# A change to a kernel

A Trainium2 kernel in raw Bass. Each change is traced through the code before it is run; then its result is given, and at the end why.

## The inputs

From the reference program:

~~~python
D_MODEL = 1024
BATCH = 1
SEQ = 256
DEPTH = 2
N_MIXERS = 3
D_FF = 2816
RMS_EPS = 1e-6
S5_WIDTH = D_MODEL
S5_GROUP = 16
S5_GROUPS = S5_WIDTH // S5_GROUP
S5_STATE = 64
S5_CHUNK = 128
S5_DT_MIN = 1e-3
S5_DT_MAX = 1e-1
SB_HEAD_DIM = 64
SB_HEADS = D_MODEL // SB_HEAD_DIM
SB_BLOCK = 128
LRU_WIDTH = D_MODEL
LRU_BLOCK_WIDTH = 256
LRU_BLOCKS = LRU_WIDTH // LRU_BLOCK_WIDTH
LRU_CONV = 4
LRU_C = 8.0
N_S5 = len(range(0, DEPTH, N_MIXERS))
N_SB = len(range(1, DEPTH, N_MIXERS))
N_LRU = len(range(2, DEPTH, N_MIXERS))
kernel_name = "hybrid_s5_stickbreak_rglru_macaron"
~~~

The reference program's inputs, by name, type and shape:

~~~text
x: float32 [1, 256, 1024]
ffn1_norm: float32 [2, 1024]
ffn1_w_in: float32 [2, 1024, 5632]
ffn1_w_out: float32 [2, 2816, 1024]
mix_norm: float32 [2, 1024]
ffn2_norm: float32 [2, 1024]
ffn2_w_in: float32 [2, 1024, 5632]
ffn2_w_out: float32 [2, 2816, 1024]
final_norm: float32 [1024]
s5_w_in: float32 [1, 1024, 1024]
s5_lam_re: float32 [1, 64, 64]
s5_lam_im: float32 [1, 64, 64]
s5_log_dt: float32 [1, 64]
s5_b_re: float32 [1, 64, 64, 16]
s5_b_im: float32 [1, 64, 64, 16]
s5_c_re: float32 [1, 64, 16, 64]
s5_c_im: float32 [1, 64, 16, 64]
s5_d: float32 [1, 1024]
s5_w_out: float32 [1, 1024, 2048]
sb_w_qkv: float32 [1, 1024, 3072]
sb_w_out: float32 [1, 1024, 1024]
lru_w_in: float32 [0, 1024, 2048]
lru_conv_w: float32 [0, 4, 1024]
lru_conv_b: float32 [0, 1024]
lru_w_a: float32 [0, 4, 256, 256]
lru_b_a: float32 [0, 4, 256]
lru_w_x: float32 [0, 4, 256, 256]
lru_b_x: float32 [0, 4, 256]
lru_lambda: float32 [0, 1024]
lru_w_out: float32 [0, 1024, 1024]
~~~

## The kernel

This version passes the check below. Parts that the changes do not touch are left out, as marked.

~~~python
import math
from contextlib import ExitStack
import concourse.bass as bass
from concourse import mybir
F32, F32R, BF16, I32 = mybir.dt.float32, mybir.dt.float32r, mybir.dt.bfloat16, mybir.dt.int32
ALU = mybir.AluOpType
ACT = mybir.ActivationFunctionType
P = 128
SEQ = 256
D = 1024
DF = 2816
KB = D // P
# ... lines 13 to 22 left out
FFN_BASE += [ATT_BASE + 4 * KB]
UNITS = FFN_BASE[3] + FFN_UNITS
BODY = 4
PREP_TURNS = range(2, NF)
AHEAD = (ATT_BASE + 3 * KB + 4, ATT_BASE + 3 * KB + 5)
TURNS = (NF - 2) // BODY
WIDE_TURNS = BODY * TURNS
# ... lines 30 to 36 stand in the diff
CH = 2 * GROUP
STEPS = 4
CHUNKS = SEQ // STEPS
QUARTERS = 4
# ... lines 41 to 47 stand in the diff
assert 2 ** len(ROTATIONS) == CHUNKS
HEAD = 64
NEG = -1e30
TWO_PI = 2 * math.pi
C1 = 6.28125
C2 = 2029 / 1048576
C3 = TWO_PI - C1 - C2
# ... lines 55 to 62 left out
def trunk(nc, x_in, gains, last_gain, wstream, lam_re, lam_im, log_dt, b_re, b_im, c_re, c_im, skip, b_turned,
          out):
    with ExitStack() as ctx:
        def sb(name, shape, dt=F32):
            return ctx.enter_context(nc.sbuf_tensor(name, shape, dt))
        def sem(name):
            return ctx.enter_context(nc.semaphore(name))
# ... lines 70 to 94 left out
        with nc.sbuf_tensor("s5_memory", [P, 26 * 1024], F32) as arena:
# ... lines 96 to 100 left out
        in_t = [arena[:, 16384 + 2048 * r:18432 + 2048 * r] for r in range(2)]
        powers_t = [arena[:, 20480 + 2048 * r:22528 + 2048 * r] for r in range(2)]
# ... lines 103 to 111 left out
        dense = [arena[:, 4096 + 2048 * k:6144 + 2048 * k].rearrange("p (a j h) -> p a j h", a=PAIRS, j=STEPS)
                 for k in range(2)]
        powers = arena[:, 2048:2560].rearrange("p (w j r a) -> p w j r a", w=2, j=STEPS, r=2)
        pool_par = arena[:, 2560:2816].rearrange("p (k w r a) -> p k w r a", k=2, w=2, r=2)
        skip_diag = ssq[:, 0:BLOCKS * CH].rearrange("p (k c) -> p k c", k=BLOCKS)
        rot = arena[:, 16384:20480].rearrange("p (r a c) -> p r a c", r=2, a=PAIRS)
# ... lines 118 to 161 left out
        sum_ready, rstd_ready = sem("sum_ready"), sem("rstd_ready")
        root_ready = sem("root_ready")
        acc_ready = sem("acc_ready")
        gu_scaled, silu_ready, h_ready = sem("gu_scaled"), sem("silu_ready"), sem("h_ready")
        low_copied, gu_summed = sem("low_copied"), sem("gu_summed")
        hhi_ready, hlo_ready = sem("hhi_ready"), sem("hlo_ready")
        const_ready, eps_ready = sem("const_ready"), sem("eps_ready")
        par_ready, par_act, par_dve = sem("par_ready"), sem("par_act"), sem("par_dve")
        powers_ready, dense_ready, padded = sem("powers_ready"), sem("dense_ready"), sem("padded")
        powers_turned, powers_copied = sem("powers_turned"), sem("powers_copied")
        powers_stored, powers_loaded, inputs_loaded = sem("powers_stored"), sem("powers_loaded"), sem("inputs_loaded")
        c_negated, c_zero_ready, in_dense_ready = sem("c_negated"), sem("c_zero_ready"), sem("in_dense_ready")
        now_cleared, now_dense, in_now_ready = sem("now_cleared"), sem("now_dense"), sem("in_now_ready")
        out_cleared, rot_half = sem("out_cleared"), sem("rot_half")
        mask_cleared, mask_ready, in_padded, kernels_done = sem("mask_cleared"), sem("mask_ready"), sem("in_padded"), sem("kernels_done")
        toep_act, toep_dve = sem("toep_act"), sem("toep_dve")
        rot_started, rot_ready, decay_ready = sem("rot_started"), sem("rot_ready"), sem("decay_ready")
        u_copied, u_moved, turned_back = sem("u_copied"), sem("u_moved"), sem("turned_back")
        rotated, unrotated, state_cleared = sem("rotated"), sem("unrotated"), sem("state_cleared")
        zeroed, skip_ready, own_done = sem("zeroed"), sem("skip_ready"), sem("own_done")
        u_ready, inflow_done, inflow_read = sem("u_ready"), sem("inflow_done"), sem("inflow_read")
# ... lines 183 to 200 left out
        def z_of(q):
            return u[:, QP * q:QP * (q + 1), :].rearrange("p a c -> p (a c)").rearrange(
                "p (j i h) -> p j i h", j=STEPS, i=4)
        def turned_z(q):
            return acc[:, q, :].rearrange("p (j t c) -> p t c j", j=STEPS, t=2)
# ... lines 206 to 211 left out
        def toep_block(half, a, j):
            src = mx[CH * a:CH * (a + 1), half, :].rearrange("p (k s) -> p k s", k=4)[:, :, 0:P - CH * j]
            dst = toep.rearrange("p (k a) s -> p k a s", a=4)[CH * j:CH * (j + 1), 4 * half:4 * half + 4, a, CH * j:P]
# ... lines 215 to 221 left out
                return ahead_hi[:, AHEAD.index(unit), :], ahead_lo[:, AHEAD.index(unit), :]
            return w_hi[:, unit % RING, :], w_lo[:, unit % RING, :]
        def h_slot(m):
            return (h_hi[:, m, :], h_lo[:, m, :]) if m < 2 else (g_hi[:, KB - 1, :], g_lo[:, KB - 1, :])
        def h_tile(n, f):
            if n in KEPT:
                return h_kept[:, f, 0, :], h_kept[:, f, 1, :]
# ... lines 229 to 235 stand in the diff
        @block.sync
        def _(sp):
            def load(unit, s, turn):
                if turn is not None:
                    sp.wait_ge(lo_ready, turn)
                sp.dma_start(raw[:, s, :], wstream[unit] if isinstance(unit, int)
                             else wstream[bass.ds(unit, 1)].rearrange("a p n -> (a p) n")).then_inc(raw_in[s], 16)
            def load_x(h):
                sp.dma_start(x[:, 2 * h:2 * h + 2, :], x_in[:, 2 * h:2 * h + 2, :]).then_inc(x_loaded[h], 16)
            for h in range(2):
                half = slice(D // 2 * h, D // 2 * (h + 1))
                for unit in range(2):
                    if h or not unit:
                        sp.dma_start(raw[:, unit, half], wstream[unit][:, half]).then_inc(
# ... lines 250 to 252 left out
            for dst, src in ((par[:, 0, :], lam_re), (par[:, 1, :], lam_im),
                             (par[0:STATE, 2, :], log_dt[0:1, :].broadcast_to([STATE, PAIRS])),
                             (par[STATE:P, 2, :], log_dt[1:2, :].broadcast_to([STATE, PAIRS]))):
                sp.dma_start(dst, src).then_inc(steps_loaded, 16)
            for unit in range(RAW, 2 * RAW):
                load(unit, unit - RAW, unit - RAW + 1)
            for dst, src in ((b_raw[:, 0], b_re), (b_raw[:, 1], b_im), (c_raw[:, 0], c_re), (c_raw[:, 1], c_im),
                             (skip_col[:, :], skip)):
                sp.dma_start(dst, src).then_inc(s5_loaded, 16)
            def store_powers():
# ... lines 263 to 281 stand in the diff
                if unit in INPUTS_READ:
                    read_inputs(*divmod(INPUTS_READ.index(unit), STEPS))
                if unit == POWERS_STORED:
                    store_powers()
                if unit in POWERS_READ:
                    read_powers(*divmod(POWERS_READ.index(unit), STEPS))
            with sp.Fori(spread, turns) as i:
                for s in range(RAW):
# ... lines 290 to 292 left out
            sp.dma_start(gain_row[:, :, :].rearrange("p h c -> p (h c)"),
                         last_gain[0:1, :].broadcast_to([P, D])).then_inc(row_loaded, 16)
            for t in range(2):
                for ready, half in ((odd_ready, 1), (even_ready, 0))[:2 - t]:
                    sp.wait_ge(ready, t + 1)
                    sp.dma_start(out[P * t:P * (t + 1), 512 * half:512 * (half + 1)],
                                 x_tok[:, 2 * t + half, :]).then_inc(stored, 16)
            sp.wait_ge(stored, 16 * 4)
        @block.scalar
        def _(act):
            def split_hi(unit, s_raw, s_ring, known=None):
# ... lines 304 to 306 left out
                elif unit >= RING and unit not in AHEAD:
# ... lines 308 to 328 left out
            def root_by_steps(n):
                act.wait_ge(sum_ready, n + 1)
                for j in range(STEPS):
                    rows = slice(CH * j, CH * (j + 1))
                    last = act.activation(rstd_step[rows, :],
                                          mx[rows, 1, 0:SEQ].rearrange("p (c j) -> p c j", j=STEPS)[:, :, j],
                                          ACT.Sqrt, scale=1.0 / D, bias=eps[rows, :])
# ... lines 336 to 408 left out
            def ffn_loop(n, first, last):
                with act.Fori(first, last) as i:
# ... lines 411 to 458 left out
            def read_powers():
                act.wait_ge(powers_turned, 1)
                act.activation(powers_rows, mx[:, 0, 0:2 * P], ACT.Copy).then_inc(powers_copied, 1)
            def group_rows():
                act.wait_ge(const_ready, 1)
                act.wait_ge(mask_cleared, 1)
                for g2 in range(2):
                    act.activation(powers_rows[:, 64 * g2:64 * (g2 + 1)].rearrange("p (j h) -> p j h", j=STEPS),
                                   ident.rearrange("p (j g h) -> p j g h", j=STEPS, g=2)[:, :, g2, :], ACT.Square,
                                   accum_out=group_mask[:, g2:g2 + 1]).then_inc(mask_ready, 1)
                    act.wait_ge(mask_ready, g2 + 1)
            def group_half(k):
                return slice(STATE * k, STATE * (k + 1)), slice(GROUP * k, GROUP * (k + 1))
            def pad_zero(r):
                act.wait_ge(c_negated, 1)
                for g2 in range(2):
                    rows, cols = group_half(g2)
                    act.activation(c_zero[rows, r, :, cols], c_raw[rows, r], ACT.Copy).then_inc(c_zero_ready, 1)
            def pad_out(k):
                r, g2, half = k // 4, k // 2 % 2, k % 2
                act.wait_ge(dense_ready, r + 1)
                act.wait_ge(out_cleared, 1)
                rows, cols = group_half(g2)
                pairs = slice(PAIRS // 2 * half, PAIRS // 2 * (half + 1))
                dst = state_out.rearrange("p r a (j c) -> p r a j c", j=STEPS)
                act.activation(dst[rows, r, pairs, :, cols], dense[r][rows, pairs], ACT.Copy).then_inc(padded, 1)
            def pad_now(r):
                act.wait_ge(now_cleared, 1)
                act.wait_ge(now_dense, r + 1)
                for g2 in range(2):
                    rows, cols = group_half(g2)
                    act.activation(in_now[rows, r, :, cols], in_dense[rows, r], ACT.Copy).then_inc(in_now_ready, 1)
            def pad_in(k):
                r, g2, half = k // 4, k // 2 % 2, k % 2
                if k == 0:
                    act.wait_ge(in_dense_ready, 2)
                    act.wait_ge(mask_ready, 2)
                    act.wait_ge(kernels_done, 2)
                elif k == 4:
                    act.wait_ge(powers_stored, 16 * 4)
                    act.wait_ge(rot_half, 1)
                src = powers_t[r].rearrange("p (a s) -> p a s", a=PAIRS)
                pairs = slice(PAIRS // 2 * half, PAIRS // 2 * (half + 1))
                act.activation(state_in[r][:, pairs, STATE * g2:STATE * (g2 + 1)], src[:, pairs, :], ACT.Copy,
                               scale=group_mask[:, g2:g2 + 1]).then_inc(in_padded, 1)
            def prep_copies(f, late):
                if f in (3, 4) and not late:
                    pad_zero(f - 3)
                if f in OUT_PAD_TURNS:
                    k = 4 * (OUT_PAD_TURNS.index(f) // 2) + 2 * (OUT_PAD_TURNS.index(f) % 2) + late
                    pad_out(k)
                if f == NOW_TURN and late or f == NOW_TURN + 1 and not late:
                    pad_now(f - NOW_TURN)
                for k in IN_PADS.get(f, ((), ()))[late]:
                    pad_in(k)
            def read_kernels(half, rows):
                act.wait_ge(zeroed, 1)
                act.wait_ge(kernels_done, half + 1)
                for a in rows:
                    for j in range(STEPS):
                        last = act.activation(*toep_block(half, a, j), ACT.Copy)
                last.then_inc(toep_act, 1)
            def prep_turn(f):
# ... lines 522 to 529 left out
                if f == POWERS_TURNED:
                    read_powers()
                prep_copies(f, 0)
                if f == DECAY_TURN:
                    act.wait_ge(rot_started, 1)
                    act.wait_ge(in_padded, 4)
                    act.activation(rho[:, :, 1:CHUNKS], par[:, 19, :].unsqueeze(2).broadcast_to(
                        [P, PAIRS, CHUNKS - 1]), ACT.Copy).then_inc(decay_ready, 1)
                if KERNEL_TURN < f <= KERNEL_TURN + 2:
                    read_kernels(f - KERNEL_TURN - 1, range(0, 2))
# ... lines 540 to 542 left out
                if KERNEL_TURN < f <= KERNEL_TURN + 2:
                    read_kernels(f - KERNEL_TURN - 1, range(2, 3))
                prep_copies(f, 1)
                split_after(g0 + 2)
            def s5_mixer():
                b = S5_BASE
                def inputs(q):
                    act.wait_ge(unit_done, b + 2 * q + 2)
                    if q == 0:
                        act.wait_ge(rot_ready, 1)
                    if q >= 2:
                        act.wait_ge(u_moved, q - 1)
                    act.activation(own_u[:, q % 2].rearrange("p t (j c) -> p t c j", j=STEPS),
                                   acc[:, q, :].rearrange("p (t c j) -> p t c j", t=2, j=STEPS),
# ... lines 557 to 570 left out
                def gelu(q):
                    act.wait_ge(y_done, q + 1)
                    act.activation(z_of(q), acc[:, q, :].rearrange("p (i j h) -> p j i h", i=4, j=STEPS),
                                   ACT.Gelu_apprx_tanh).then_inc(z_ready, 1)
                def round_z(q):
                    act.wait_ge(z_turned, q + 1)
                    act.activation(m_hi[:, 2 * q:2 * q + 2, :].rearrange("p t (c j) -> p t c j", j=STEPS),
                                   turned_z(q), ACT.Copy).then_inc(m_hi_ready, 2)
                def low_z(q):
                    act.wait_ge(z_reduced, q + 1)
                    act.activation(m_lo[:, 2 * q:2 * q + 2, :].rearrange("p t (c j) -> p t c j", j=STEPS),
# ... lines 582 to 687 left out
            for h in range(2):
                half = slice(D // 2 * h, D // 2 * (h + 1))
# ... lines 690 to 728 left out
        def _(dve):
            count = [0]
            def step(ins):
                count[0] += 1
                ins.then_inc(dve_step, 1)
                dve.wait_ge(dve_step, count[0])
            def split_lo(n):
                dve.wait_ge(hi_ready, n + 1)
                hi, lo = weights(n)
                dve.tensor_tensor(lo, raw[:, n % RAW, :], hi.bitcast(F32), ALU.subtract).then_inc(lo_ready, 1)
# ... lines 739 to 741 left out
            def scale_gu(m, wait_units, bank=None):
# ... lines 743 to 745 left out
                dve.tensor_tensor(tmp[:, m, 0:2, :], bank.rearrange("p (r t) -> p r t", r=2),
                                  rstd[:, :].unsqueeze(1).broadcast_to([P, 2, SEQ]), ALU.mult).then_inc(gu_scaled, 1)
# ... lines 748 to 751 left out
            def hidden_low(m, n_f, slot):
# ... lines 753 to 755 left out
                dve.tensor_tensor(lo, tmp[:, m, 3, :], hi.bitcast(F32), ALU.subtract).then_inc(hlo_ready, 1)
# ... lines 757 to 775 left out
            def sum_gu(m, n_wide, n_f):
                dve.wait_ge(low_copied, n_wide)
                dve.tensor_tensor(tmp[:, m, 0:2, :], (mx, gu)[m][:, :, 0:SEQ], tmp[:, m, 2:4, :],
                                  ALU.add).then_inc(gu_summed, 1)
                dve.wait_ge(gu_summed, n_wide)
                dve.tensor_tensor(tmp[:, m, 0:2, :], tmp[:, m, 0:2, :],
                                  rstd[:, :].unsqueeze(1).broadcast_to([P, 2, SEQ]), ALU.mult).then_inc(gu_scaled, 1)
            def ffn_turn(n, i):
                base = FFN_BASE[n]
                for m in range(BODY):
                    g0 = gate_unit(base, 2 + m)
                    f1 = BODY * i + (NF * n + 2 + m + 1)
                    for k in (-1, 0, 1):
# ... lines 789 to 791 left out
                        elif k == 1 and not last_turn(m, i):
                            sum_gu(m % 2, BODY * i + (WIDE_TURNS * (n - 1) + m + 1), f1)
                        n0 = g0 + k + RING
                        if not isinstance(i, int) or n0 + 3 * BODY * i < UNITS:
                            dve.wait_ge(hi_ready, 3 * BODY * i + (n0 + 1))
                            dve.tensor_tensor(w_lo[:, n0 % RING, :], raw[:, n0 % RAW, :],
                                              w_hi[:, n0 % RING, :].bitcast(F32),
                                              ALU.subtract).then_inc(lo_ready, 1)
# ... lines 800 to 809 left out
            def kept_update(n, d):
                if d < 4:
                    dve.wait_ge(unit_done, FFN_BASE[n] + EARLY_HALF[-1] + 1)
                elif d < KB - 1:
# ... lines 814 to 817 left out
                step(dve.scalar_tensor_tensor(x[:, d, :], bank[:, 0:SEQ], 0.5, x[:, d, :], ALU.mult, ALU.add))
                dve.scalar_tensor_tensor(x[:, d, :], bank[:, SEQ:2 * SEQ], 0.5, x[:, d, :], ALU.mult,
                                         ALU.add).then_inc(x_ready, 1)
# ... lines 821 to 841 left out
            def ffn_loop(n, first, last):
                with dve.Fori(first, last) as i:
# ... lines 844 to 849 left out
            def low_part(n, d):
                dve.wait_ge(ghi_ready, KB * n + d + 1)
                dve.scalar_tensor_tensor(g_lo[:, d, :], x[:, d, :], gain[:, n, d:d + 1], g_hi[:, d, :].bitcast(F32),
                                         ALU.mult, ALU.subtract).then_inc(g_ready, 1)
            def ffn_update(n, bank):
# ... lines 855 to 859 left out
                dve.scalar_tensor_tensor(two, acc[:, bank, :], 0.5, two, ALU.mult, ALU.add).then_inc(x_ready, 2)
# ... lines 861 to 870 left out
            def out_product(k):
                r, part = k // 3, k % 3
                mine = dense[r]
                other = (dense[1], spare.rearrange("p (a j h) -> p a j h", a=PAIRS, j=STEPS))[r]
                each = lambda x_: x_.unsqueeze(2).broadcast_to([P, PAIRS, STEPS, GROUP])
                power = lambda i: powers[:, 1, :, i, :].rearrange("p j a -> p a j").unsqueeze(3).broadcast_to(
                    [P, PAIRS, STEPS, GROUP])
                if part == 0:
# ... lines 879 to 882 left out
                elif part == 1:
                    if k == 1:
                        dve.wait_ge(c_negated, 1)
                    step(dve.tensor_tensor(other, each(c_raw[:, 1 - r]), power(1), ALU.mult))
                else:
                    dve.tensor_tensor(mine, mine, other, (ALU.add, ALU.subtract)[r]).then_inc(dense_ready, 1)
            def in_product(k):
# ... lines 890 to 900 stand in the diff
                elif k == 3:
                    step(dve.tensor_tensor(powers_t[1], powers_t[1], in_t[0], ALU.mult))
                elif k == 4:
                    dve.tensor_tensor(powers_t[1], powers_t[1], powers_t[0], ALU.add).then_inc(in_dense_ready, 1)
# ... lines 905 to 922 stand in the diff
                for j in range(STEPS):
                    last = dve.tensor_copy(*toep_block(half, 3, j))
                last.then_inc(toep_dve, 1)
            def prep_turn(f):
                g0 = gate_unit(FFN_BASE[0], f)
                if f == NF - 1:
                    scale_gu(f % 2, g0 + 1)
                    split_after(g0 - 1)
                    hidden(f % 2, f + 1, 2)
                    split_after(g0)
                    split_after(g0 + 1)
                    return
                split_after(g0 - 1)
                split_after(g0)
                if 0 <= f - FIRST_PRODUCT < 6:
# ... lines 938 to 959 stand in the diff
                    if p > 1:
                        dve.wait_ge(sq_added, 3 * n + p - 1)
                    dve.tensor_tensor(ssq[:, :], ssq[:, :], two_squares(p), ALU.add).then_inc(sq_added, 1)
            def root_by_steps(n):
                dve.wait_ge(root_ready, n + 1)
                dve.reciprocal(rstd_step[:, :], rstd_step[:, :]).then_inc(rstd_ready, 1)
                dve.wait_ge(rstd_ready, n + 1)
            def s5_scale_u(q):
# ... lines 968 to 970 left out
                dve.tensor_tensor(u[:, QP * q:QP * (q + 1), :], acc[:, q, :].rearrange("p (a c) -> p a c", a=QP),
                                  rstd_step[:, :].unsqueeze(1).broadcast_to([P, QP, CHUNKS]),
                                  ALU.mult).then_inc(u_ready, 1)
            def tables(q):
                both = rot[:, :, QP * q:QP * (q + 1), :].rearrange("p r a c -> p r (a c)")
                return both, both[:, 0, :], both[:, 1, :]
            def s5_scan(q):
# ... lines 978 to 991 left out
                dve.tensor_tensor(mod[:, 0, :], mod[:, 0, :], mod[:, 1, :], ALU.add).then_inc(turned_back, 1)
                dve.wait_ge(inflow_read, q + 1)
                dve.tensor_tensor(mod[:, 3, :], mod[:, 3, :], mod[:, 2, :], ALU.subtract).then_inc(turned_back, 1)
                for r in range(2):
                    dve.wait_ge(turned_back, 2 * q + r + 1)
                    dve.tensor_tensor_scan(mod[:, 1 + r, :], decay, mod[:, 3 * r, :], 0.0, ALU.mult,
                                           ALU.add).then_inc(v_scanned, 1)
            def s5_state(q):
# ... lines 1000 to 1007 left out
                dve.tensor_tensor(real[:, :, 1:CHUNKS], each(0), each(3), ALU.subtract)
# ... lines 1009 to 1013 left out
                dve.tensor_tensor(state_im[:, q % 2, :, 1:CHUNKS], each(1), each(2), ALU.add).then_inc(state_ready, 1)
            def s5_low(q):
                dve.wait_ge(m_hi_ready, 2 * q + 2)
                m = (t[:, 2 * q:2 * q + 2, :].rearrange("p t (c j) -> p t c j", j=STEPS) for t in (m_lo, m_hi))
                lo, hi = m
                for t in range(2):
                    last = dve.tensor_tensor(lo[:, t], turned_z(q)[:, t], hi[:, t].bitcast(F32), ALU.subtract)
                last.then_inc(m_ready, 2)
            def s5_mixer():
# ... lines 1023 to 1046 left out
                for cb in range(KB):
# ... lines 1048 to 1054 left out
                    dve.tensor_tensor(x[:, cb, :], x[:, cb, :], tmp[:, cb % 2, 3, :], ALU.add).then_inc(x_ready, 1)
# ... lines 1056 to 1059 left out
            def attention():
# ... lines 1061 to 1074 left out
                def softplus(cb):
                    dve.wait_ge(ln_ready, cb + 1)
                    step(dve.scalar_tensor_tensor(sp_[:, :, :], z_banks(cb), 0.0, az[:, cb % 2], ALU.max, ALU.add))
# ... lines 1078 to 1080 left out
                    dve.tensor_tensor(sp_lo[:, :, :], sp_[:, :, :], sp_hi[:, :, :].bitcast(F32),
                                      ALU.subtract).then_inc(sp_ready, 1)
                def low_o(cb):
                    dve.wait_ge(m_hi_ready, KB + cb + 1)
                    dve.tensor_tensor(m_lo[:, cb, :], acc[:, cb % 2, 0:SEQ], m_hi[:, cb, :].bitcast(F32),
                                      ALU.subtract).then_inc(m_ready, 1)
# ... lines 1087 to 1106 left out
                for cb in range(KB):
                    dve.wait_ge(unit_done, b + 3 * KB + cb + 1)
                    dve.tensor_tensor(x[:, cb, :], x[:, cb, :], out_bank(cb), ALU.add).then_inc(x_ready, 1)
# ... lines 1110 to 1116 left out
            for h in range(2):
                half = slice(D // 2 * h, D // 2 * (h + 1))
                for unit in range(2):
                    dve.wait_ge(hi_ready if h else half_hi, unit + 1)
                    dve.tensor_tensor(w_lo[:, unit, half], raw[:, unit, half], w_hi[:, unit, half].bitcast(F32),
                                      ALU.subtract).then_inc(lo_ready if h else half_lo, 1)
# ... lines 1123 to 1150 left out
            def updated(bank):
# ... lines 1152 to 1155 left out
                dve.scalar_tensor_tensor(y_tok[:, bank, :], acc[:, bank, :], 0.5, x_tok[:, bank, :], ALU.mult,
                                         ALU.add).then_inc(tok_ready, 1)
# ... lines 1158 to 1161 left out
            def first_sum(t):
                dve.wait_ge(tok_squared, 2 * t + 1)
                dve.tensor_scalar(bias_tok[:, t:t + 1], sum_tok[:, 2 * t:2 * t + 1], 1.0 / D, EPS, ALU.mult,
                                  ALU.add).then_inc(bias_ready, 1)
# ... lines 1166 to 1189 left out
        def _(pe):
            def three(dst, unit_slot, cols, hi, lo, start, stop, check=False):
                if isinstance(unit_slot, int):
                    unit_slot = w_hi[:, unit_slot, :], w_lo[:, unit_slot, :]
                a, b_ = unit_slot[0][:, cols], unit_slot[1][:, cols]
# ... lines 1195 to 1197 left out
            def column_unit(dst, s, kbs=range(KB)):
                for kb in kbs:
                    last = three(dst, s, slice(P * kb, P * kb + P), g_hi[:, kb, :], g_lo[:, kb, :],
# ... lines 1201 to 1211 left out
            def two_units(bank, n, ready, first, hi, lo, kbs=range(KB)):
                for kb in kbs:
                    if kb == 0:
                        pe.wait_ge(lo_ready, n + 2)
                    pe.wait_ge(ready, first + kb + 1)
                    for r in range(2):
                        mm = three(bank[:, SEQ * r:SEQ * (r + 1)], (n + r) % RING, slice(P * kb, P * kb + P),
# ... lines 1219 to 1221 left out
            def down_block(d, s, m, first=False, stop=False):
                hi, lo = h_slot(m)
                return three(acc[:, d // 2, SEQ * (d % 2):SEQ * (d % 2 + 1)], s, slice(P * d, P * d + P),
                             hi, lo, first, stop, check=True)
            def token_block(bank, s, m, first=False, stop=False):
                hi, lo = h_slot(m)
                tokens, cols = slice(P * (bank // 2), P * (bank // 2 + 1)), slice(512 * (bank % 2), 512 * (bank % 2 + 1))
                pe.matmul(acc[:, bank, :], hi[:, tokens], w_hi[:, s, cols], start=first, stop=False,
                          skip_group_check=True)
                pe.matmul(acc[:, bank, :], hi[:, tokens], w_lo[:, s, cols], start=False, stop=False,
                          skip_group_check=True)
                return pe.matmul(acc[:, bank, :], lo[:, tokens], w_hi[:, s, cols], start=False, stop=stop,
# ... lines 1234 to 1276 left out
            def down_unit(n, s, m, first=False):
                if n == 3:
                    for bank in range(4):
                        mm = token_block(bank, s, m, first=first)
                    mm.then_inc(unit_done, 1)
                    return
                for d in range(KB):
                    mm = down_block(d, s, m, first=first and d % 2 == 0)
# ... lines 1285 to 1290 left out
            def first_squares(p):
# ... lines 1292 to 1297 left out
                if p == KB // 2 - 1:
                    pe.sem_inc(sq_added, 1)
# ... lines 1300 to 1307 left out
            def ffn_first(n, norm_index):
# ... lines 1309 to 1319 left out
                else:
                    for pair in range(KB // 2):
                        for r in range(2):
                            pe.wait_ge(lo_ready if pair >= 2 else half_lo, r + 1)
                            for kb in (2 * pair, 2 * pair + 1):
                                pe.wait_ge(g_ready, kb + 1)
                                mm = three(gu[:, 0, SEQ * r:SEQ * (r + 1)], r, slice(P * kb, P * kb + P),
# ... lines 1327 to 1333 left out
            def ffn_second(n):
# ... lines 1335 to 1352 left out
                down_unit(n, (g + 2) % RING, 0, first=True)
            def ffn_turn(n, i):
                base = FFN_BASE[n]
                for m in range(BODY):
# ... lines 1357 to 1369 left out
                    elif not last_turn(m + 1, i):
# ... lines 1371 to 1373 left out
            def ffn_loop(n, first, last):
                with pe.Fori(first, last) as i:
                    ffn_turn(n, i)
                ffn_turn(n, last)
            def ffn_tail(n):
# ... lines 1379 to 1382 left out
                for bank, k in order:
# ... lines 1384 to 1393 left out
                    elif k == 1:
# ... lines 1395 to 1402 left out
            def kernels(half, part):
# ... lines 1404 to 1409 left out
                for k in range(4 * half + 2 * part, 4 * half + 2 * part + 2):
                    at = P * (k % 4)
                    for r in range(2):
                        for a in range(4):
                            pe.matmul(mx[CH * a:CH * (a + 1), half, at:at + CH], in_now[:, r, 4 * k + a, :],
                                      c_zero[:, r, 4 * k + a, :], start=k % 4 == 0 and r == 0, stop=False,
                                      skip_group_check=True)
                    for r in range(2):
                        for a in range(4):
                            pe.matmul(mx[CH * a:CH * (a + 1), half, at + CH:at + P],
                                      in_now[:, r, 4 * k + a, :], state_out[:, r, 4 * k + a, 0:3 * CH],
                                      start=False, stop=False, skip_group_check=True)
                    for a in range(4):
                        mm = pe.matmul(mx[CH * a:CH * (a + 1), half, at:at + CH], ident[:, CH * a:CH * (a + 1)],
                                       skip_diag[:, k, :], start=False, stop=True, skip_group_check=True)
                if part:
                    mm.then_inc(kernels_done, 1)
            def prep_turn(f):
# ... lines 1428 to 1435 left out
                if f == KERNEL_TURN + 1:
# ... lines 1437 to 1439 left out
                if f == KERNEL_TURN:
                    kernels(0, 0)
                if f == KERNEL_TURN + 1:
# ... lines 1443 to 1449 left out
            def s5_move(q):
                pe.wait_ge(u_copied, q + 1)
                for i in range(4):
                    for j in range(STEPS):
                        dst = acc[CH * j:CH * (j + 1), q, :].rearrange("p (t i c) -> p t i c", t=2, i=4)[:, :, i, :]
                        src = own_u[:, q % 2, :, CHUNKS * j:CHUNKS * (j + 1)]
                        mm = pe.matmul(dst, ident[:, CH * i:CH * (i + 1)], src, start=True, stop=True)
                mm.then_inc(u_moved, 1)
            def s5_inflow(q):
# ... lines 1459 to 1466 left out
                for a in range(QP):
                    for r in range(2):
                        for g2 in range(2):
                            half = slice(STATE * g2, STATE * (g2 + 1))
# ... lines 1471 to 1479 left out
            def y_of(q, a):
                rows = slice(CHUNKS * (a // 4), CHUNKS * (a // 4 + 1))
                return acc[rows, q, P * (a % 4):P * (a % 4 + 1)]
# ... lines 1483 to 1492 left out
            def s5_turn(q):
                pe.wait_ge(z_ready, q + 1)
                zq = u[:, QP * q:QP * (q + 1), :].rearrange("p a c -> p (a c)")
                for j in range(STEPS):
                    mm = pe.transpose(acc[:, q, P * j:P * (j + 1)], zq[:, P * j:P * (j + 1)], ident[:, :])
                mm.then_inc(z_turned, 1)
            def s5_reduce(q):
# ... lines 1500 to 1502 left out
                high = m_hi[:, 2 * q:2 * q + 2, :].rearrange("p t (c j) -> p j t c", j=STEPS)
                zq = u[:, QP * q:QP * (q + 1), :].rearrange("p a c -> p (a c)")
                for j in range(STEPS):
# ... lines 1506 to 1510 left out
            def value_gate(cb, kbs, passes, first=False, last=False, rs=range(2)):
                n = S5_BASE + KB + 2 * cb
                for kb in kbs:
# ... lines 1514 to 1518 left out
                    for r in rs:
                        for p in passes:
                            w_, m_ = (w_lo if p[:2] == "lo" else w_hi), (m_lo if p[3:] == "lo" else m_hi)
                            w = w_[:, (n + r) % RING, P * kb:P * kb + P]
                            mm = pe.matmul(gu[:, cb % 2, SEQ * r:SEQ * (r + 1)], w, m_[:, kb, :],
                                           start=first and kb == kbs[0] and r == 0 and p == passes[0],
# ... lines 1525 to 1527 left out
            def s5_mixer():
# ... lines 1529 to 1562 left out
                value_gate(0, early, ("hi*hi",), first=True)
                value_gate(1, early, ("hi*hi",), first=True)
# ... lines 1565 to 1585 left out
            def output_unit(dst, s):
                for kb in range(KB):
                    mm = three(dst, s, slice(P * kb, P * kb + P), m_hi[:, kb, :], m_lo[:, kb, :],
                               kb == 0, kb == KB - 1)
                mm.then_inc(unit_done, 1)
            def attention():
                b = ATT_BASE
                for kb in range(KB):
# ... lines 1594 to 1596 left out
                    for t in range(2):
                        gh, gl = g_hi[:, kb, P * t:P * (t + 1)], g_lo[:, kb, P * t:P * (t + 1)]
                        for half in range(2):
                            if kb == 0:
                                pe.wait_ge(x_ready, 3 * KB + 2 * t + half + 1)
                            cols = slice(512 * half, 512 * half + 512)
                            dst = acc[:, 2 * t + half, :]
                            pe.matmul(dst, gh, w_hi[:, s, cols], start=kb == 0, stop=False)
                            pe.matmul(dst, gh, w_lo[:, s, cols], start=False, stop=False)
                            mm = pe.matmul(dst, gl, w_hi[:, s, cols], start=False, stop=kb == KB - 1)
# ... lines 1607 to 1620 left out
                def logits(cb):
# ... lines 1622 to 1624 left out
                    elif cb == 1:
# ... lines 1626 to 1629 left out
                    for hh in range(2):
                        rows = slice(HEAD * hh, HEAD * (hh + 1))
                        q_, k_ = qk[rows, cb % 2, 0, :], qk[rows, cb % 2, 1, :]
# ... lines 1633 to 1637 left out
                    for hh in range(2):
                        on_diagonal = z[:, hh, :].rearrange("p (b c) -> p b c", c=P)[:, 0:3:2, :]
                        mm = pe.matmul(on_diagonal, ident_b[:, :], big_b[:, :].unsqueeze(1).broadcast_to([P, 2, P]),
# ... lines 1641 to 1664 left out
                def first_outputs(pair, kbs):
# ... lines 1666 to 1670 left out
                    for kb in kbs:
                        pe.wait_ge(m_ready, KB + kb + 1)
                        for r in range(2):
                            mm = three(out_bank(2 * pair + r), (n + r) % RING, slice(P * kb, P * kb + P),
# ... lines 1675 to 1732 left out
        def _(pool):
            count = [0]
            def step(ins):
                count[0] += 1
                ins.then_inc(pool_step, 1)
                pool.wait_ge(pool_step, count[0])
            def norm(n):
                for p in range(1, KB // 2):
# ... lines 1741 to 1743 left out
                    pool.tensor_tensor(ssq[:, :], ssq[:, :], two_squares(p), ALU.add).then_inc(sq_added, 1)
            def s5_rates():
# ... lines 1746 to 1750 left out
                tt(par[:, 18, :], par[:, 18, :], par[:, 19, :], ALU.add).then_inc(par_ready, 1)
            def s5_half_angles():
# ... lines 1753 to 1762 left out
                pool.tensor_scalar(pr(8), pr(8), -1.0, math.pi / 2, ALU.mult, ALU.add).then_inc(par_ready, 1)
            def s5_powers():
# ... lines 1765 to 1794 left out
                pool.sem_inc(powers_ready, 1)
# ... lines 1796 to 1807 left out
            def s5_skip():
                pool.wait_ge(s5_loaded, 16 * S5_ARRAYS)
                pool.wait_ge(sum_ready, 1)
                for a in range(4):
                    rows = slice(CH * a, CH * (a + 1))
# ... lines 1813 to 1815 left out
                pool.sem_inc(skip_ready, 1)
# ... lines 1817 to 1820 left out
            def s5_now():
# ... lines 1822 to 1824 left out
                for r in range(2):
# ... lines 1826 to 1829 left out
                    pool.tensor_tensor(in_dense[:, r], in_dense[:, r], in_tmp,
                                       (ALU.subtract, ALU.add)[r]).then_inc(now_dense, 1)
                    pool.wait_ge(now_dense, r + 1)
            def s5_tables():
# ... lines 1834 to 1836 left out
                for k in range(SMALL_ROTATIONS):
                    n = 2 ** k
                    t = [rotation_tmp(k)[:, r, :, 0:n] for r in range(2)]
                    re, im = rot[:, 0, :, 0:n], rot[:, 1, :, 0:n]
                    l_re, l_im = (wide(i, n) for i in ROTATIONS[k])
# ... lines 1842 to 1847 left out
                pool.sem_inc(rot_started, 1)
# ... lines 1849 to 1864 left out
            pool.sem_inc(const_ready, 1)
# ... lines 1866 to 1883 left out
            pool.wait_ge(rot_ready, 1)
# ... lines 1885 to 1889 left out
def lay_out(a):
# ... lines 1891 to 1907 left out
    def kept_ffn(w_in, w_out):
# ... lines 1909 to 1913 left out
        for p in range(KEPT_PAIRS):
            rows = w_out[2 * P * p:2 * P * (p + 1)].reshape(2, P, D).transpose(1, 0, 2)
# ... lines 1916 to 1974 left out
~~~

## The check

Each version is built for the chip and then run in the instruction-level simulator with its race detector on. The run must end, and the outputs must be finite and agree with the reference within bounds. A version can fail by a data race, a semaphore race, a deadlock, NaN or inf, wrong values, a read of memory that it has not written, or a refusal by the build. The simulator fills memory that was never written with NaN and refuses most reads of bytes that still belong to an earlier tile.

## Change 1, to the kernel above

~~~diff
--- before.py
+++ after.py
@@ -30,7 +30,8 @@
 assert (NF - 2) % BODY == 0 and (3 * BODY) % RAW == 0 and (3 * BODY) % RING == 0
 STEP_ARRAYS, S5_ARRAYS = 4, 5
 POWERS_TURNED, POWERS_STORED, POWERS_READ, INPUTS_READ = 5, 24, range(25, 33), range(9, 25, 2)
-OUT_PAD_TURNS, NOW_TURN = (6, 7, 9, 10), 14
+READ_COLS = 512
+OUT_PAD_TURNS, NOW_TURN = (6, 7, 9, 10), 13
 IN_PADS = {17: ((0,), (1,)), 18: ((2,), (3, 4)), 19: ((), (5,)), 20: ((6,), (7,))}
 GROUP, STATE = 16, 64
 PAIRS = 32
@@ -41,7 +42,7 @@
 QP = PAIRS // QUARTERS
 PAIR_ORDER = (0, 4, 1, 5, 2, 6, 3, 7)
 BLOCKS = PAIRS // 4
-FIRST_PRODUCT, KERNEL_TURN, FIRST_ROTATED, DECAY_TURN = 3, 15, 16, 19
+FIRST_PRODUCT, KERNEL_TURN, FIRST_ROTATED, LAST_ROTATED, DECAY_TURN = 3, 15, 16, 18, 19
 SMALL_ROTATIONS = 4
 WARM_UP = 12
 ROTATIONS = [(0, 1), (2, 3), (4, 5), (6, 7), (8, 9), (10, 11)]
@@ -229,7 +230,7 @@
             return h_slot(2 if f == NF - 1 else f % 2)
         def last_turn(m, i):
             return isinstance(i, int) and i == TURNS - 1 and m == BODY - 1
-        powers_dram = nc.dram_tensor("powers_dram", (2, STEPS, 2, PAIRS, STATE), F32, kind="Internal").ap()
+        powers_dram = nc.dram_tensor("powers_dram", (STEPS, 2, 2, PAIRS, STATE), F32, kind="Internal").ap()
         block = ctx.enter_context(nc.Block())
         def slot(ring, unit):
             return unit % ring
@@ -263,19 +264,20 @@
                 sp.wait_ge(powers_copied, 1)
                 for k in range(2):
                     for g2 in range(2):
-                        sp.dma_start(powers_dram[g2, 2 * k:2 * k + 2].rearrange("j r a p -> (j r a) p"),
+                        sp.dma_start(powers_dram[2 * k:2 * k + 2, g2],
                                      powers_rows[:, P * k + STATE * g2:P * k + STATE * (g2 + 1)]).then_inc(
                             powers_stored, 16)
-            def read_powers(r, j):
-                if r == 0 and j == 0:
+            def read_powers(r, part):
+                if r == 0 and part == 0:
                     sp.wait_ge(powers_stored, 16 * 4)
-                for g2 in range(2):
-                    first = CH * j + GROUP * g2
-                    sp.dma_start(powers_t[r][first:first + GROUP, :],
-                                 powers_dram[g2, j, r:r + 1].rearrange("r a p -> r (a p)").broadcast_to(
-                                     [GROUP, PAIRS * STATE])).then_inc(powers_loaded, 16)
-            def read_inputs(r, j):
-                sp.dma_start(in_t[r][CH * j:CH * (j + 1), :], b_turned[r]).then_inc(inputs_loaded, 16)
+                cols = slice(READ_COLS * part, READ_COLS * (part + 1))
+                rows = powers_dram[:, :, r].rearrange("j g a p -> (j g) (a p)")[:, cols]
+                sp.dma_start(powers_t[r][:, cols],
+                             rows.unsqueeze(1).broadcast_to([2 * STEPS, GROUP, READ_COLS])).then_inc(powers_loaded, 16)
+            def read_inputs(r, part):
+                cols = slice(READ_COLS * part, READ_COLS * (part + 1))
+                sp.dma_start(in_t[r][:, cols], b_turned[r:r + 1, :, cols].broadcast_to(
+                    [STEPS, CH, READ_COLS])).then_inc(inputs_loaded, 16)
             turns, spread = UNITS // RAW, POWERS_READ[-1] // RAW + 1
             for unit in range(2 * RAW, RAW * spread):
                 load(unit, slot(RAW, unit), unit - RAW + 1)
@@ -890,11 +892,11 @@
                 real = dense[0].rearrange("p a j h -> p (a j h)")
                 if k == 0:
                     dve.wait_ge(inputs_loaded, 16 * 2 * STEPS)
-                    dve.wait_ge(powers_loaded, 16 * 2 * STEPS)
+                    dve.wait_ge(powers_loaded, 16 * STEPS)
                     dve.wait_ge(padded, 4)
                     dve.tensor_tensor(real, powers_t[0], in_t[0], ALU.mult)
                 elif k == 1:
-                    dve.wait_ge(powers_loaded, 16 * 4 * STEPS)
+                    dve.wait_ge(powers_loaded, 16 * 2 * STEPS)
                     dve.tensor_tensor(spare, powers_t[1], in_t[1], ALU.mult)
                 elif k == 2:
                     step(dve.tensor_tensor(powers_t[0], powers_t[0], in_t[1], ALU.mult))
@@ -905,18 +907,25 @@
                 else:
                     dve.wait_ge(in_dense_ready, 1)
                     dve.tensor_tensor(powers_t[0], real, spare, ALU.subtract).then_inc(in_dense_ready, 1)
-            def s5_rotation(k, r):
+            def s5_rotation(k, r, part):
                 n = 2 ** k
                 t = [rotation_tmp(k)[:, i, :, 0:n] for i in range(2)]
-                re, im = rot[:, 0, :, 0:n], rot[:, 1, :, 0:n]
+                parts = rot[:, 0, :, 0:n], rot[:, 1, :, 0:n]
                 l_re, l_im = (par[:, i, :].unsqueeze(2).broadcast_to([P, PAIRS, n]) for i in ROTATIONS[k])
-                if r == 0:
-                    dve.tensor_tensor(t[0], re, l_re, ALU.mult)
-                    step(dve.tensor_tensor(t[1], im, l_im, ALU.mult))
+                if part == 0:
+                    dve.tensor_tensor(t[0], parts[r], l_re, ALU.mult)
+                elif part == 1:
+                    step(dve.tensor_tensor(t[1], parts[1 - r], l_im, ALU.mult))
                 else:
-                    dve.tensor_tensor(t[0], im, l_re, ALU.mult)
-                    step(dve.tensor_tensor(t[1], re, l_im, ALU.mult))
-                step(dve.tensor_tensor(rot[:, r, :, n:2 * n], t[0], t[1], (ALU.subtract, ALU.add)[r]))
+                    step(dve.tensor_tensor(rot[:, r, :, n:2 * n], t[0], t[1], (ALU.subtract, ALU.add)[r]))
+            def last_rotation(f, part):
+                if 0 <= f - LAST_ROTATED < 3:
+                    i = 2 * (f - LAST_ROTATED) + part
+                    if i == 0:
+                        dve.wait_ge(kernels_done, 2)
+                    s5_rotation(SMALL_ROTATIONS + 1, i // 3, i % 3)
+                    if i == 5:
+                        dve.sem_inc(rot_ready, 1)
             def read_kernels(half):
                 dve.wait_ge(zeroed, 1)
                 dve.wait_ge(kernels_done, half + 1)
@@ -938,22 +947,21 @@
                     out_product(f - FIRST_PRODUCT)
                 elif 6 <= f - FIRST_PRODUCT < 12:
                     in_product(f - FIRST_PRODUCT - 6)
+                last_rotation(f, 0)
                 scale_gu(f % 2, g0 + 2)
+                last_rotation(f, 1)
                 if KERNEL_TURN < f <= KERNEL_TURN + 2:
                     read_kernels(f - KERNEL_TURN - 1)
                 hidden_high(f % 2, f + 1)
                 split_after(g0 + 1)
                 hidden_low(f % 2, f + 1, f % 2)
-                if 0 <= f - FIRST_ROTATED < 4:
+                if 0 <= f - FIRST_ROTATED < 2:
                     if f == FIRST_ROTATED:
                         dve.wait_ge(rot_started, 1)
-                    if f == FIRST_ROTATED + 2:
-                        dve.wait_ge(kernels_done, 2)
-                    s5_rotation(SMALL_ROTATIONS + (f - FIRST_ROTATED) // 2, (f - FIRST_ROTATED) % 2)
+                    for part in range(3):
+                        s5_rotation(SMALL_ROTATIONS, f - FIRST_ROTATED, part)
                     if f == FIRST_ROTATED + 1:
                         dve.sem_inc(rot_half, 1)
-                    if f == FIRST_ROTATED + 3:
-                        dve.sem_inc(rot_ready, 1)
             def add_squares(n):
                 for p in range(1, KB // 2):
                     dve.wait_ge(sq_ready, 4 * n + p + 1)
~~~

### Trace

1. Hunks in order.
   - Constants: `READ_COLS = 512` is new; `NOW_TURN` goes from 14 to 13.
   - `LAST_ROTATED = 18` is new.
   - `powers_dram` becomes (STEPS, 2, 2, PAIRS, STATE).
   - SP: the store drops its rearrange. `read_powers` issues one DMA per call instead of two, by column quarter. `read_inputs` issues one DMA per call, by column quarter over all 128 rows. Semaphores are `powers_stored`, `powers_loaded` and `inputs_loaded`.
   - DVE `in_product`: the `powers_loaded` thresholds are halved.
   - DVE `s5_rotation` is cut into three parts. `last_rotation` spreads k=5 over turns 18, 19 and 20 and gives `rot_ready`.
   - DVE `prep_turn`: two `last_rotation` calls surround `scale_gu`; the old tail keeps only k=4, at turns 16 and 17.

2. Constants and reach. STEPS is 4 and PAIRS * STATE is 2048, so four parts of 512 cover a row of `powers_t` and of `in_t`. `POWERS_READ` has 8 units, and `divmod(index, STEPS)` gives (0,0) to (1,3). `INPUTS_READ` is 9, 11, ..., 23, also 8 units. DF / P is 22, so turn 20 is still an ordinary preparation turn; only f = 21 takes the early return. All six calls of `last_rotation` are reached.

3. Does the store still put each value where the read looks? `powers` is laid out (w, j, r, a), so a 128-column block holds two j, two r and 32 a. Row j*64 + r*32 + a of block k carries j = 2k + j. The destination `powers_dram[2 * k:2 * k + 2, g2]` has dims (2, 2, 32, 64) in order j, r, a, p. The source `powers_rows[:, P * k + STATE * g2:...]` is (128, 64). Both walk 8192 elements in j, r, a, p order. With k and g2 over 0 and 1, all 4*2*2*32*64 = 32768 elements are stored, so no part of the DRAM tensor is left unwritten.

4. The read of powers. The strides of `powers_dram` are j 8192, g 4096, r 2048, a 64, p 1. With r fixed, `"j g a p -> (j g) (a p)"` merges j and g (8192 = 2 * 4096) and a and p (2048 contiguous). The broadcast is [8, 16, 512]. Element (2j+g, h, c) lands in destination row 16*(2j+g)+h = 32j+16g+h, which is the old `CH * j + GROUP * g2` plus h. First trip: r=0, columns 0:512. Middle: r=1, part 0, at unit 29. Last: r=1, columns 1536:2048, at unit 32. The values agree with the old layout.

5. The read of inputs. `b_turned[r:r + 1, :, cols]` is [1, 32, 512], broadcast to [4, 32, 512]. Row 32j+q receives `b_turned[r, q]`, as the old per-j copies did. After eight DMAs every row and column of both `in_t` tiles is written.

6. Are the new operand pairs legal? The three DMAs have equal element counts but differently split dims: 128x64 against 2x2x32x64, 128x512 against 8x16x512, and 128x512 against 4x32x512. The SBUF side takes its partitions from dim 0 only, and the step-0 dim is on the source, which the Trainium skill's DMA page allows. The same page chooses k from each side's own slowest dim: 8 for the powers reads, 4 for the inputs, 2 for the stores. It also records DMAs with the two sides' dims split differently as running. Descriptors stay far below 65,535 per engine: 128 runs of 2 KiB make a read. Whether the builder insists on equal shapes is not shown, and no printed line makes it refuse.

7. Counts. Inputs: 8 DMAs of 16 give 128 = `16 * 2 * STEPS`, unchanged. Powers, r=0: 4 DMAs give 64 = `16 * STEPS`; both r give 128 = `16 * 2 * STEPS`. No threshold is out of reach.

8. Can `powers_loaded >= 64` be met by r=1 increments while an r=0 DMA is unfinished? The DMA page warns that DMAs sharing a semaphore can do this, and with k = 8 half of each count is posted at once. On silicon this stays a real concern. The r=1 DMAs start at unit 29, each behind its own position in SP's load loop, where `load` waits `lo_ready`. The unit-to-turn helper and ring sizes are left out, so whether that pacing orders them after the DVE wait cannot be settled. The change keeps the same unit boundary between r=0 and r=1, and both wait positions. The old code posted 8 DMAs per r against 128 and so had the same prefix-count form; the change introduces no new kind of ambiguity, although the risk itself is not closed.

9. Store before read: SP waits `powers_stored` at 16 * 4 before the first powers read, four stores of 16. The full count orders the DRAM accesses. Later reads follow that wait on SP.

10. Is overwriting whole rows by columns early a hazard? `rot` shares arena columns 16384:20480 with `in_t`. Its Pool writer's initial waits are left out, but all input DMAs are counted before `in_product(0)`, and `in_t[1]` and `in_t[0]` are last read at k = 2 and 3, with k unchanged by turn. No printed earlier tenant of these columns appears.

11. `NOW_TURN = 13`. `pad_now(0)` runs late in ACT turn 13 and `pad_now(1)` early in turn 14. They wait `now_cleared` and `now_dense`, both from Pool work. Could they wait on DVE's turn 14? DVE turn 14 first needs splits that ACT issues at the end of turn 13, so a `now_cleared` that needed `in_product(5)` would close a cycle. The printed lines of the loop in `s5_now` subtract or add `in_tmp` into `in_dense` and increment `now_dense`, with no `in_dense_ready` in view; its opening waits and the clearing are left out, as is the place of `in_now`. No printed edge makes the cycle. The consumer, `kernels(0, 0)`, is still at turn 15, so moving the copies earlier does not starve it.

12. Rotation algebra. r=0: part 0 is re*l_re, part 1 is im*l_im, part 2 subtracts. r=1: im*l_re, re*l_im, add. This matches the old code. At k=4, turns 16 and 17 run all three parts, fill columns 16:32, and raise `rot_half` once at turn 17.

13. k=5 by hand: f=18 gives (r0,p0) and (r0,p1); f=19 gives (r0,p2) and (r1,p0); f=20 gives (r1,p1) and (r1,p2). Part 1 and part 2 each go through `step`, which waits for completion. Part 0 carries no increment, but a stepped part 1 stands between it and the read in part 2, on the strict-FIFO Vector queue. The Vector page says one intervening DVE op removes the stale read. The second use of t[0] follows a stepped part 2.

14. `kernels_done >= 2` is now awaited at f=18 before `scale_gu`. Can this stall PE? DVE has already waited it at f=17 in `read_kernels(1)`, so it adds no new edge.

15. Scratch lifetime: `rotation_tmp(5)` now lives across `scale_gu`, hidden work and ACT copies. `scale_gu` writes `tmp[:, m, 0:2]`. ACT's `pad_in` waits `rot_half`, not `rot_ready`, so even the old code had those copies unordered with k=5 scratch; a shared region would have raced. ACT's `rho` write at turn 19 waits `in_padded`, likewise independent. The scratch address is left out.

16. `rot_ready` still rises once, now at turn 20, after the final stepped write. Its printed waiters are the mixer's `inputs(0)`, after the first feed-forward, and a Pool wait that follows the tables. DVE reaches the increment without needing either.

17. Weighing: layouts, counts and arithmetic agree. Residual risks are unseen pacing for `powers_loaded`, the unseen dependency of `now_cleared`, and the builder's view of unequal DMA shapes. The riskiest new access is the broadcast read of `powers_dram`, closed by the `powers_stored` wait and the row formula 32j+16g+h. A pass is the more likely outcome.

Verdict before the run: it passes the check (chance of passing: 77 in 100).

### Result

The version failed with a semaphore race.

~~~text
SemaphoreRace: DVE (I-2169) waits for semaphore $145 powers_loaded >= 64, which can be met by SP (I-129) (incremented it to 16), SP (I-132) (incremented it to 32), SP (I-135) (incremented it to 48), SP (I-138) (incremented it to 64) and also by SP (I-138) (incremented it to 64), SP (I-141) (incremented it to 80), SP (I-144) (incremented it to 96), SP (I-147) (incremented it to 112): on hardware the wait may pass after either.
~~~

## Trying a fix

Step 8 found this: I-129 to I-138 load r=0, while I-141 to I-147 load r=1 on the same `powers_loaded`. Each DMA gives 16, so any four meet DVE's 64. Each r needs its own semaphore; pacing SP would instead hold back its weight loads.

~~~diff
--- before.py
+++ after.py
@@ -171,5 +171,6 @@
         powers_ready, dense_ready, padded = sem("powers_ready"), sem("dense_ready"), sem("padded")
         powers_turned, powers_copied = sem("powers_turned"), sem("powers_copied")
-        powers_stored, powers_loaded, inputs_loaded = sem("powers_stored"), sem("powers_loaded"), sem("inputs_loaded")
+        powers_stored, inputs_loaded = sem("powers_stored"), sem("inputs_loaded")
+        powers_loaded = [sem("powers_loaded_re"), sem("powers_loaded_im")]
         c_negated, c_zero_ready, in_dense_ready = sem("c_negated"), sem("c_zero_ready"), sem("in_dense_ready")
         now_cleared, now_dense, in_now_ready = sem("now_cleared"), sem("now_dense"), sem("in_now_ready")
@@ -274,5 +275,5 @@
                 rows = powers_dram[:, :, r].rearrange("j g a p -> (j g) (a p)")[:, cols]
                 sp.dma_start(powers_t[r][:, cols],
-                             rows.unsqueeze(1).broadcast_to([2 * STEPS, GROUP, READ_COLS])).then_inc(powers_loaded, 16)
+                             rows.unsqueeze(1).broadcast_to([2 * STEPS, GROUP, READ_COLS])).then_inc(powers_loaded[r], 16)
             def read_inputs(r, part):
                 cols = slice(READ_COLS * part, READ_COLS * (part + 1))
@@ -893,9 +894,9 @@
                 if k == 0:
                     dve.wait_ge(inputs_loaded, 16 * 2 * STEPS)
-                    dve.wait_ge(powers_loaded, 16 * STEPS)
+                    dve.wait_ge(powers_loaded[0], 16 * STEPS)
                     dve.wait_ge(padded, 4)
                     dve.tensor_tensor(real, powers_t[0], in_t[0], ALU.mult)
                 elif k == 1:
-                    dve.wait_ge(powers_loaded, 16 * 2 * STEPS)
+                    dve.wait_ge(powers_loaded[1], 16 * STEPS)
                     dve.tensor_tensor(spare, powers_t[1], in_t[1], ALU.mult)
                 elif k == 2:
~~~

Four DMAs of 16 now give each semaphore exactly 64, and each DVE wait counts all of them, so no uncounted increment can stand in. One more semaphore is taken; the message shows number 145 of 256, so room is likely. A left-out use of `powers_loaded` would break the build. The first fault may also have hidden a race on the unseen `rotation_tmp(5)` scratch or in the earlier `NOW_TURN`. A pass is more likely. Chance of passing: 80 in 100.

The patched version passed the check.

The run confirms the two semaphores; the patched version was not run on a chip. The patch cures the fault, keeps the column-quarter reads and costs one more semaphore. "any four meet DVE's 64" holds as a sum, but the message names two sets only. `inputs_loaded` needs no such mending, since its wait asks for all eight DMAs. No race showed on `rotation_tmp(5)` or `NOW_TURN`, which the forecast raised from left-out lines.

## Why change 1 failed

The rule is on the Trainium skill's DMA page: an increment from a later DMA can fill a wait's count before an earlier DMA has landed. By that page the new shapes give k = 8, so SP posts 8 of each 16 at once. The old `[16, 2048]` reads gave k = 16, nothing posted early; that this satisfied the checker is likely, not shown. It does not by itself make the old wait safe on a chip, because the 16 engines finish independently and a later DMA's early engines can still fill the count.

The trace in hindsight. Step 8 found the exact hazard and then set it aside, though it admitted the risk was not closed: "the change introduces no new kind of ambiguity". It rested on the old code having "the same prefix-count form", so the passing result was taken as protection.

Printed lines already showed a difference. Step 6 worked out k = 8 for the new reads, and the old `[GROUP, PAIRS * STATE]` broadcast into 16 rows gives k = 16. The threshold also fell from eight DMAs to four. Step 8 mentions that half of each count is posted at once, but does not set it against the old k = 16.

Step 8 also looked to the `lo_ready` pacing. In the printed `load`, that wait gates issue by weight splits, not by DVE's wait on `powers_loaded`. The message shows that it does not hold the first three r=1 parts back until DVE's wait has passed. The patched version leaves that pacing as it was and passes.

Step 7's counts are right but test only reachability. Step 17 ranked the hazard as residual when it should have led; the broadcast read that it called riskiest was sound, and step 4's row formula holds. Step 6's remark that the DMA page records DMAs with differently split sides as running does not hold: the page names that split only in a list of runs that timed out over their descriptor counts.

To carry over. When DMAs that share a semaphore are regrouped and a wait asks for less than the total, check whether later DMAs can be in flight at that wait, and recompute k for the new shapes; one semaphore per group awaited in full removes the ambiguity.
